# A change to a kernel

A Trainium2 kernel in Tile for eight cores. Each change is traced through the code before it is run; then its result is given, and at the end why.

## The inputs

From the reference program:

~~~python
D_MODEL = 4096
BATCH = 1
SEQ = 256
DEPTH = 1
PLE_DIM = 256
HEAD_DIM = 128
D_MIX = D_MODEL
D_GDN = D_MIX // 2
D_ATT = D_MIX - D_GDN
GDN_V_HEADS = D_GDN // HEAD_DIM
GDN_K_HEADS = GDN_V_HEADS // 2
GDN_KEY_DIM = GDN_K_HEADS * HEAD_DIM
CONV_WIDTH = 5
CONV_DIM = 2 * GDN_KEY_DIM + D_GDN
GDN_CHUNK = 64
ATT_HEADS = D_ATT // HEAD_DIM
DILATED_PATTERNS = ((128, 1), (512, 4), (2048, 16))
ROPE_THETA = 10000.0
LN_EPS = 1e-5
RMS_EPS = 1e-6
NEG_INF = -1e30
SPLITS = (GDN_KEY_DIM, GDN_KEY_DIM, D_GDN, D_GDN, 2 * GDN_V_HEADS, 2 * GDN_V_HEADS,
          D_ATT, D_ATT, D_ATT, D_ATT)
N_IN = sum(SPLITS)
SPLIT_POINTS = tuple(int(c) for c in np.cumsum(SPLITS)[:-1])
kernel_name = 'hybrid_gdn_dilated_attention_encoder_layer'
_first_inputs = setup_float32
_narrow_inputs = setup_float32
~~~

The reference program's inputs, by name, type and shape, before any split over the cores:

~~~text
x: bfloat16 [1, 256, 4096]
p: bfloat16 [1, 1, 256, 256]
w_in: bfloat16 [1, 4096, 14400]
conv_w: bfloat16 [1, 5, 4096]
a_log: bfloat16 [1, 2, 16]
dt_bias: bfloat16 [1, 2, 16]
gdn_norm_w: bfloat16 [1, 128]
w_out: bfloat16 [1, 4096, 4096]
ln1_g: bfloat16 [1, 4096]
ln1_b: bfloat16 [1, 4096]
w_ple_gate: bfloat16 [1, 4096, 4096]
w_ple_up: bfloat16 [1, 256, 4096]
ln2_g: bfloat16 [1, 4096]
ln2_b: bfloat16 [1, 4096]
~~~

## The kernel

This version passes the check below.

~~~python
import numpy as np
import ml_dtypes
import concourse.bass as bass
import concourse.tile as tile
from concourse import mybir
F32 = mybir.dt.float32
BF = mybir.dt.bfloat16
ACT = mybir.ActivationFunctionType
OP = mybir.AluOpType
AX = mybir.AxisListType
NC = 8
S = 256
D = 4096
KT = 32
ALPHA = 2.0 ** 0.25
LN_EPS = 1e-5
O_Q, O_K, O_V, O_Z, O_A = 0, 1024, 2048, 4096, 6144
O_QB, O_KB, O_VB, O_ZB = 6208, 8256, 10304, 12352
def input_shard_spec():
    w8 = ("core_a", "core_b", "hbm")
    return {
        "a_log": (None, None, w8),
        "dt_bias": (None, None, w8),
        "w_out": (None, None, w8),
        "w_ple_gate": (None, None, w8),
        "w_ple_up": (None, None, w8),
    }
def _consts():
    bf = ml_dtypes.bfloat16
    j = np.arange(128)[:, None]
    i = np.arange(128)[None, :]
    ident = (j == i)
    rot = np.zeros((128, 128))
    for d in range(64):
        rot[d + 64, d] = -1.0
        rot[d, d + 64] = 1.0
    up = (j <= i)
    lo = (j >= i)
    ones = np.ones((128, 128))
    bd32 = (j // 32 == i // 32)
    bd64 = (j // 64 == i // 64)
    parts = [ident, rot, up, ones, lo, ones]
    for d in range(2):
        st = (j < i) if d == 0 else (j > i)
        parts += [st & bd32, -1.0 * (st & bd64 & ~bd32), -1.0 * (st & ~bd64)]
    cb = np.concatenate([np.asarray(p, np.float32) for p in parts], axis=1).astype(bf)
    pos = np.arange(256, dtype=np.float32)
    inv = (1.0 / (np.float32(10000.0) ** (np.arange(64, dtype=np.float32) / 64))).astype(np.float32)
    ang = (pos[None, :] * inv[:, None]).astype(np.float32)
    cos = np.concatenate([np.cos(ang)] * 2, axis=0)
    sin = np.concatenate([np.sin(ang)] * 2, axis=0)
    sc = np.float32(128 ** -0.5)
    qi = np.arange(256)[:, None]
    kj = np.arange(256)[None, :]
    cnt = (np.abs(qi - kj) <= 64).astype(np.float32) + (qi % 4 == kj % 4) + (qi % 16 == kj % 16)
    msk = np.where(cnt > 0, np.log(np.maximum(cnt, 1)), -1e30).astype(np.float32)
    msk = msk.reshape(2, 128, 256).transpose(1, 0, 2).reshape(128, 512)
    cf = np.concatenate([cos * sc, sin * sc, cos, sin, msk], axis=1).astype(np.float32)
    sel = np.zeros((16, 256), np.float32)
    for r in range(8):
        sel[r * 2, 0:128] = 1.0 / D
        sel[r * 2 + 1, 128:256] = 1.0 / D
    return cb, cf, sel, ident.astype(np.float32).astype(bf)
def kernel(tc: tile.TileContext, ins: dict, outs: list) -> None:
    nc = tc.nc
    out = outs[0]
    cb_np, cf_np, sel_np, id_np = _consts()
    cb_d = nc.inline_tensor(cb_np, name="cbf")
    cf_d = nc.inline_tensor(cf_np, name="cfp")
    sel_d = nc.inline_tensor(sel_np, name="csel")
    id_d = nc.inline_tensor(id_np, name="cid")
    x, p, w_in, conv_w = ins["x"], ins["p"], ins["w_in"], ins["conv_w"]
    groups = [list(range(NC))]
    pid = nc.sync.partition_id()
    pidv = nc.vector.partition_id()
    from contextlib import ExitStack
    with ExitStack() as es:
        cp = es.enter_context(tc.sbuf_pool(name="const", bufs=1))
        wp = es.enter_context(tc.sbuf_pool(name="w", bufs=9))
        sp = es.enter_context(tc.sbuf_pool(name="work", bufs=1))
        pa = es.enter_context(tc.psum_pool(name="pa", bufs=2))
        pb = es.enter_context(tc.psum_pool(name="pb", bufs=4))
        pc = es.enter_context(tc.psum_pool(name="pc", bufs=2))
        def psa(shape, dt=F32):
            return pa.tile(shape, dt, name="acc", tag="acc")
        def psb(shape, dt=F32):
            return pb.tile(shape, dt, name="tmp", tag="tmp")
        def psc(shape, dt=F32):
            return pc.tile(shape, dt, name="att", tag="att")
        share = {"yall": ("xtok", 1), "gall": ("xtok", 1), "ofin": ("xT", 1), "tt": ("E", 1), "ah": ("Pm", 1), "t2": ("upo", 1),
                 "abw": ("E", 1), "abx": ("A1", 1), "xo": ("A0", 1), "tb": ("A1", 1), "tq": ("A2", 1), "cols0": ("P21", 2), "cols1": ("P21", 2), "rows0": ("P20", 2), "rows1": ("P20", 2), "wrm": ("wrm", 1), "t2b": ("ex", 2),
                 "t2t": ("pT", 1), "fin": ("zbs", 1),
                 "rstd": ("Pt0", 2), "nmr": ("Pt0", 2), "s1r2": ("Pt1", 2), "s1ga": ("Pt1", 2),
                 "mu": ("P20", 2), "var": ("P20", 2), "s2r2": ("P21", 2), "s2ga": ("P21", 2),
                 "rs": ("oT2", 1), "pTt": ("vT", 1),
                 "k2": ("k2", 1)}
        def st(shape, dt, name):
            tag, bufs = share.get(name, (name, 1))
            return sp.tile(shape, dt, name=name, tag=tag, bufs=bufs)
        ident_t = cp.tile([128, 128], BF, name="ident")
        nc.scalar.dma_start(out=ident_t[:], in_=id_d[:, :])
        ident = ident_t[:]
        one1 = cp.tile([128, 1], BF, name="one1")
        nc.vector.memset(one1[:], 1.0)
        wrm = cp.tile([128, 512], BF, name="wrm")
        nc.vector.memset(wrm[:], 0.0)
        def warm(t, n):
            for _ in range(n):
                last = nc.tensor.matmul(t[:], wrm[:, 0:128], wrm[:], start=True, stop=True)
            return last
        warm(psc([128, 512]), 7)
        xtok = st([128, 2, D], BF, "xtok")
        xv = x[0].rearrange("(b t) d -> t b d", t=128)
        def wchunk():
            return wp.tile([128, 4128], BF, name="wt", tag="wt")
        class W:
            def __init__(self, offs, width, parts=2):
                self.t = []
                for hf in range(2):
                    t = wchunk()[:, 0:4096].rearrange("p (k c) -> p k c", c=256)
                    self.t.append(t)
                self.offs, self.width, self.kk = offs, width, KT // parts
                self.parts = parts
            def load(self, i, only=None):
                k0 = i * self.kk
                t = self.t[k0 // 16]
                for n, o in enumerate(self.offs):
                    if only is not None and n != only:
                        continue
                    nc.sync.dma_start(
                        out=t[:, k0 % 16:k0 % 16 + self.kk, n * self.width:(n + 1) * self.width],
                        in_=w_in[0, k0 * 128:(k0 + self.kk) * 128, bass.ds(o, self.width)].rearrange("(k p) c -> p k c", p=128))
            def all(self):
                for i in range(self.parts):
                    self.load(i)
                return self
            def __call__(self, k, sl):
                return self.t[k // 16][:, k % 16, sl]
        w_v = W([pid * 256 + O_V], 256, parts=4)
        w_qk = W([pid * 128 + O_K, pid * 128 + O_Q], 128)
        for qd in range(4):
            nc.sync.dma_start(out=xtok[:, :, qd * 1024:(qd + 1) * 1024], in_=xv[:, :, qd * 1024:(qd + 1) * 1024])
            w_v.load(qd)
            if qd == 0:
                abw = st([128, 4, 64 + S], BF, "abw")
                wab, xs = abw[:, :, 0:64], abw[:, :, 64:64 + S]
                xo = st([128, 2, 512], BF, "xo")
                nc.sync.dma_start(out=xo[:], in_=xv[:, :, bass.ds(pid * 512, 512)])
                nc.sync.dma_start(out=wab, in_=w_in[0, bass.ds(pid * 512, 512), O_A:O_A + 64].rearrange("(k p) c -> p k c", p=128))
        cwr = st([5, 512], BF, "cwr")
        nc.sync.dma_start(out=cwr[:, 0:128], in_=conv_w[0, :, bass.ds(pid * 128, 128)])
        nc.sync.dma_start(out=cwr[:, 128:256], in_=conv_w[0, :, bass.ds(pid * 128 + 1024, 128)])
        nc.sync.dma_start(out=cwr[:, 256:512], in_=conv_w[0, :, bass.ds(pid * 256 + 2048, 256)])
        w_qk.load(0, only=0)
        w_qk.load(1, only=0)
        w_z = W([pid * 256 + O_Z], 256, parts=4).all()
        w_qk.load(0, only=1)
        cb = cp.tile([128, cb_np.shape[1]], BF, name="cb")
        nc.sync.dma_start(out=cb[:], in_=cb_d[:, :])
        w_qk.load(1, only=1)
        blk = lambda n, m=1: cb[:, n * 128:(n + m) * 128]
        rotm, up, upones, lo, ones = blk(1), blk(2), blk(2, 2), blk(4), blk(3)
        oneslo = blk(3, 2)
        mk = [[blk(6 + d * 3 + n) for n in range(3)] for d in range(2)]
        adt = st([128, 2, 4], BF, "adt")
        nc.gpsimd.dma_start(out=adt[:, 0, :], in_=ins["a_log"][0].rearrange("a b -> (a b)").partition_broadcast(128))
        nc.gpsimd.dma_start(out=adt[:, 1, :], in_=ins["dt_bias"][0].rearrange("a b -> (a b)").partition_broadcast(128))
        nwr = st([1, 128], BF, "nwr")
        nc.gpsimd.dma_start(out=nwr[:], in_=ins["gdn_norm_w"][:, :])
        lnr = st([64, 128], BF, "lnr")
        nc.gpsimd.dma_start(out=lnr[0:32, :], in_=ins["ln1_g"][0, :].rearrange("(k p) -> k p", p=128))
        nc.gpsimd.dma_start(out=lnr[32:64, :], in_=ins["ln1_b"][0, :].rearrange("(k p) -> k p", p=128))
        w_qb = W([pid * 256 + O_QB], 256).all()
        cf = cp.tile([128, cf_np.shape[1]], F32, name="cf")
        nc.sync.dma_start(out=cf[:], in_=cf_d[:, :])
        cosq, sinq, cosk, sink = [cf[:, n * 256:(n + 1) * 256] for n in range(4)]
        amask = cf[:, 1024:1536]
        xT = st([128, KT, S], BF, "xT")
        acc_v = [psa([128, S]) for _ in range(2)]
        for qd in range(4):
            for g in range(qd * 2, qd * 2 + 2):
                t = psb([128, 4, S], BF)
                for kk in range(4):
                    for b in range(2):
                        nc.tensor.transpose(t[:, kk, b * 128:(b + 1) * 128], xtok[:, b, (g * 4 + kk) * 128:(g * 4 + kk + 1) * 128], ident)
                if g % 2 == 0:
                    nc.vector.tensor_copy(xT[:, g * 4:(g + 1) * 4, :], t[:])
                else:
                    nc.scalar.copy(xT[:, g * 4:(g + 1) * 4, :], t[:])
            if qd == 1:
                t = psb([128, 4, S], BF)
                for kk in range(4):
                    for b in range(2):
                        nc.tensor.transpose(t[:, kk, b * 128:(b + 1) * 128], xo[:, b, kk * 128:(kk + 1) * 128], ident)
                nc.vector.tensor_copy(xs, t[:])
                abp = psb([128, 2, 64])
                for b in range(2):
                    for k in range(4):
                        nc.tensor.matmul(abp[:, b, :], xs[:, k, b * 128:(b + 1) * 128], wab[:, k, :], start=(k == 0), stop=(k == 3))
                abx = st([128, 2, NC, 16], F32, "abx")
                for b in range(2):
                    nc.vector.tensor_copy(abx[:, 0, :, b * 8:(b + 1) * 8].rearrange("p r (c h) -> p r c h", h=2), abp[:, b, :].rearrange("p (c r h) -> p r c h", r=NC, h=2))
                with tc.collective(replica_groups=groups, shared_outs=[abx[:, 1]], sems=1) as cc:
                    (recv,) = cc.sems
                    inc = cc.remote_dma_broadcast_einops(abx[:, 1], abx[:, 0], remote_sem=recv, rearrange="R p S f -> S p R f")
                    cc.wait_inc(recv, inc, acquire=[abx[:, 1]])
            for c in range(2):
                for k in range(qd * 8, qd * 8 + 8):
                    nc.tensor.matmul(acc_v[c][:], w_v(k, slice(c * 128, (c + 1) * 128)), xT[:, k, :], start=(k == 0), stop=(k == KT - 1))
        cwT = st([128, 4, 5], F32, "cwT")
        t = psb([128, 4, 8], BF)
        for n in range(4):
            nc.tensor.transpose(t[:, n, 0:5], cwr[:, n * 128:(n + 1) * 128], ident[0:5, 0:5])
        nc.vector.tensor_copy(cwT[:], t[:, :, 0:5])
        def proj_fm(wt, c):
            a = psa([128, S])
            for k in range(KT):
                nc.tensor.matmul(a[:], wt(k, slice(c * 128, (c + 1) * 128)), xT[:, k, :], start=(k == 0), stop=(k == KT - 1))
            return a
        ea = st([128, 4], F32, "ea")
        nc.scalar.activation(ea[:], adt[:, 0, :], ACT.Exp)
        qT = st([128, S], BF, "qT")
        kT_ = st([128, S], BF, "kT")
        vT = st([128, 2, S], BF, "vT")
        dsts = [qT[:], kT_[:], vT[:, 0, :], vT[:, 1, :]]
        def conv_silu(n, a):
            raw = sp.tile([128, S + 4], F32, name="raw", tag="raw", bufs=3)
            nc.gpsimd.memset(raw[:, 0:2], 0.0)
            nc.gpsimd.memset(raw[:, S + 2:S + 4], 0.0)
            rawc = nc.scalar.copy(raw[:, 2:S + 2], a[:])
            cv = sp.tile([128, S], F32, name="cv", tag="cv", bufs=2)
            nc.vector.tensor_scalar(cv[:], raw[:, 0:S], cwT[:, n, 0:1], None, OP.mult)
            for tp in range(1, 5):
                nc.vector.scalar_tensor_tensor(cv[:], raw[:, tp:tp + S], cwT[:, n, tp:tp + 1], cv[:], OP.mult, OP.add)
            th = sp.tile([128, S], F32, name="th", tag="th", bufs=2)
            nc.scalar.activation(th[:], cv[:], ACT.Tanh, scale=0.5)
            nc.vector.scalar_tensor_tensor(dsts[n], th[:], 1.0, cv[:], OP.add, OP.mult)
            return rawc.ins
        conv_silu(2, acc_v[0])
        conv_silu(3, acc_v[1])
        k_raw = conv_silu(1, proj_fm(w_qk, 0))
        abr = st([128, 2, 8], F32, "abr")
        nc.vector.tensor_reduce(abr[:].rearrange("p b f -> p (b f)"), abx[:, 1].rearrange("p r f -> p f r"), AX.X, OP.add)
        spi = st([128, 2, 8], F32, "spi")
        abv = abr[:].rearrange("p b (c h) -> p b c h", h=2)
        spv = spi[:].rearrange("p b (c h) -> p b c h", h=2)
        dtb = adt[:, 1, :].rearrange("p (d h) -> p d h", h=2)
        nc.vector.tensor_tensor(spv[:, :, 0:2, :], abv[:, :, 0:2, :], dtb.unsqueeze(1).to_broadcast([128, 2, 2, 2]), OP.add)
        nc.vector.tensor_scalar(spv[:, :, 2:4, :], abv[:, :, 2:4, :], -1.0, None, OP.mult)
        spe = st([128, 16], F32, "spe")
        spf = spi[:].rearrange("p b c -> p (b c)")
        with tc.issue_after(k_raw):
            nc.scalar.activation(spe[:], spf, ACT.Abs)
        nc.scalar.activation(spe[:], spe[:], ACT.Exp, scale=-1.0)
        lnin = st([128, 18], F32, "lnin")
        nc.vector.tensor_scalar(lnin[:, 0:16], spe[:], 1.0, None, OP.add)
        k2 = st([128, S], BF, "k2")
        nc.vector.tensor_tensor(k2[:], kT_[:], kT_[:], OP.mult)
        ssk = psb([128, 2])
        for b in range(2):
            nc.tensor.matmul(ssk[:, b:b + 1], k2[:, b * 128:(b + 1) * 128], one1[:], start=True, stop=True)
        nc.vector.tensor_scalar(lnin[:, 16:18], ssk[:], 4e-6, None, OP.add)
        lno = st([128, 18], F32, "lno")
        nc.scalar.activation(lno[:], lnin[:], ACT.Ln)
        spl, lnk = lno[:, 0:16], lno[:, 16:18]
        nk = st([128, 2], F32, "nk")
        nc.scalar.activation(nk[:], lnk, ACT.Exp, scale=0.5)
        sp_ = st([128, 2, 2, 4], F32, "sp_")
        nc.vector.scalar_tensor_tensor(sp_[:].rearrange("p b c h -> p (b c h)"), spf, 0.0, spl, OP.max, OP.add)
        gf = st([128, 2, 4], F32, "gf")
        ghl = st([128, 2, 2, 4], BF, "ghl")
        for b in range(2):
            nc.vector.scalar_tensor_tensor(gf[:, b, :], sp_[:, b, 0, :], -1.0, ea[:], OP.mult, OP.mult)
        nc.vector.tensor_copy(ghl[:, :, 0, :], gf[:])
        nc.vector.tensor_tensor(ghl[:, :, 1, :], gf[:], ghl[:, :, 0, :], OP.subtract)
        def silu2(a, dst):
            zz = sp.tile([128, S], F32, name="zz", tag="raw", bufs=3)
            nc.scalar.activation(zz[:], a[:], ACT.Tanh, scale=0.5)
            nc.vector.scalar_tensor_tensor(dst, zz[:], 1.0, a[:], OP.add, OP.mult)
        zs = st([128, 2, S], F32, "zs")
        for h in range(2):
            silu2(proj_fm(w_z, h), zs[:, h, :])
        conv_silu(0, proj_fm(w_qk, 1))
        gcol = psb([128, 2, 4])
        gcs = st([128, 2, 4], F32, "gcs")
        for blkj in range(2):
            for d in range(2):
                F = d
                hds = slice(d * 2, d * 2 + 2)
                mm = [(up if d == 0 else lo, blkj)]
                if blkj != F:
                    mm.append((ones, F))
                seq = [(m, lb, hl) for (m, lb) in mm for hl in range(2)]
                for n, (m, lb, hl) in enumerate(seq):
                    nc.tensor.matmul(gcol[:, blkj, hds], m, ghl[:, lb, hl, hds], start=(n == 0), stop=(n == len(seq) - 1))
        nc.vector.tensor_copy(gcs[:], gcol[:])
        ebias = st([128, 2, 4], F32, "ebias")
        for b in range(2):
            nc.vector.tensor_scalar(ebias[:, b, :], sp_[:, b, 1, :], lnk[:, b:b + 1], -1.0, OP.add, OP.mult)
        vtok = st([128, 2, 2, 128], BF, "vtok")
        t = psb([128, 2, 2, 128], BF)
        for b in range(2):
            for h in range(2):
                nc.tensor.transpose(t[:, b, h, :], vT[:, h, b * 128:(b + 1) * 128], ident)
        for b in range(2):
            nc.vector.tensor_scalar(vtok[:, b, :, :], t[:, b, :, :], nk[:, b:b + 1], None, OP.mult)
        E = st([128, 4, 2, S], BF, "E")
        for hd in range(4):
            d = hd // 2
            gr = psb([128, S])
            F = d
            for hl in range(2):
                lhs = ghl[:, F, hl, hd:hd + 1].to_broadcast([128, 128])
                nc.tensor.matmul(gr[:], lhs, upones if d == 0 else oneslo, start=(hl == 0), stop=False)
            for hl in range(2):
                lhs = ghl[:, 1 - F, hl, hd:hd + 1].to_broadcast([128, 128])
                sl = slice(128, 256) if d == 0 else slice(0, 128)
                nc.tensor.matmul(gr[:, sl], lhs, up if d == 0 else lo, start=False, stop=(hl == 1))
            ex = sp.tile([128, 2, S], F32, name="ex", tag="ex", bufs=2)
            for b in range(2):
                sl = slice(0, 256) if b == F else slice(b * 128, b * 128 + 128)
                nc.vector.tensor_scalar(ex[:, b, sl], gr[:, sl], gcs[:, b, hd:hd + 1], 0.0, OP.subtract, OP.min)
                nc.scalar.activation(E[:, hd, b, sl], ex[:, b, sl], ACT.Exp, bias=ebias[:, b, hd:hd + 1])
        q2 = st([128, S], BF, "q2")
        nc.scalar.activation(q2[:], qT[:], ACT.Square, scale=float(np.sqrt(0.065536)))
        kkp = psb([128, 4, 128])
        kqp = psb([128, 4, 128])
        for b in range(2):
            nc.tensor.matmul(kkp[:, 2 * b:2 * b + 2, :], kT_[:, b * 128:(b + 1) * 128], kT_[:], start=True, stop=True)
        for b in range(2):
            nc.tensor.matmul(kqp[:, 2 * b:2 * b + 2, :], kT_[:, b * 128:(b + 1) * 128], qT[:], start=True, stop=True)
        kk = st([128, 4, 128], BF, "kk")
        nc.scalar.copy(kk[:], kkp[:])
        kq = st([128, 4, 128], BF, "kq")
        nc.scalar.copy(kq[:], kqp[:])
        A = [st([128, 4, 2, 128], BF, f"A{n}") for n in range(3)]
        AFS = st([128, 4, 128], BF, "AFS")
        Pm = st([128, 4, 4, 128], BF, "Pm")
        for d in range(2):
            for n in range(3):
                km = sp.tile([128, 2, 128], BF, name="km", tag="km", bufs=4)
                nc.gpsimd.tensor_tensor(km[:], kk[:, 0:4:3, :], mk[d][n].unsqueeze(1).to_broadcast([128, 2, 128]), OP.mult)
                for h in range(2):
                    hd = d * 2 + h
                    Ev = E[:, hd, :, :].rearrange("p b (c i) -> p (b c) i", i=128)[:, 0:4:3, :]
                    nc.vector.tensor_tensor(A[n][:, hd, :, :], km[:], Ev, OP.mult)
            kqm = sp.tile([128, 2, 128], BF, name="kqm", tag="km", bufs=4)
            nc.gpsimd.tensor_tensor(kqm[:], kq[:, 0:4:3, :], (up if d == 0 else lo).unsqueeze(1).to_broadcast([128, 2, 128]), OP.mult)
            for h in range(2):
                hd = d * 2 + h
                F = d
                nc.vector.scalar_tensor_tensor(AFS[:, hd, :], kk[:, 1 if d == 0 else 2, :], -1.0, E[:, hd, F, (1 - F) * 128:(2 - F) * 128], OP.mult, OP.mult)
                o_ = 1 if d == 0 else 2
                nc.vector.tensor_tensor(Pm[:, hd, 0:4:3, :], kqm[:], E[:, hd, :, :].rearrange("p b (c i) -> p (b c) i", i=128)[:, 0:4:3, :], OP.mult)
                nc.vector.tensor_tensor(Pm[:, hd, o_, :], kq[:, o_, :], E[:, hd, F, (1 - F) * 128:(2 - F) * 128], OP.mult)
        cp_eng = [0]
        def evac(o, i, e=None):
            if (cp_eng[0] if e is None else e) % 2 == 0:
                nc.vector.tensor_copy(o, i)
            else:
                nc.scalar.copy(o, i)
            cp_eng[0] += 1
        P = A[0]
        Pc, Pt, Xc = [None] * 2, [None] * 2, [None] * 2
        for b in range(2):
            Pc[b] = [P[:, hd, b, :] for hd in range(4)]
            t = psb([128, 4, 128], BF)
            for hd in range(4):
                nc.tensor.transpose(t[:, hd, :], Pc[b][hd], ident)
            Pt[b] = sp.tile([128, 4, 128], BF, name="Pt", tag=f"Pt{b}", bufs=2)
            evac(Pt[b][:], t[:], b)
            Xc[b] = sp.tile([128, 4, 128], BF, name="Xc", tag=f"X{b}", bufs=2)
            for hd in range(4):
                nc.gpsimd.tensor_tensor(Xc[b][:, hd, :], ident, Pc[b][hd], OP.subtract)
        for lv in range(4):
            last = lv == 3
            for b in range(2):
                t1 = psb([128, 4, 128])
                for hd in range(4):
                    nc.tensor.matmul(t1[:, hd, :], Pc[b][hd], Pt[b][:, hd, :], start=True, stop=True)
                Pt2 = sp.tile([128, 4, 128], BF, name="Pt", tag=f"Pt{b}", bufs=2)
                evac(Pt2[:], t1[:], b)
                if not last:
                    t2 = psb([128, 4, 128])
                    for hd in range(4):
                        nc.tensor.matmul(t2[:, hd, :], Pt[b][:, hd, :], Pc[b][hd], start=True, stop=True)
                    P2 = sp.tile([128, 4, 128], BF, name="P2", tag=f"P2{b}", bufs=2)
                    evac(P2[:], t2[:], b + 1)
                    Pc[b] = [P2[:, hd, :] for hd in range(4)]
                Pt[b] = Pt2
            for b in range(2):
                t3 = psb([128, 4, 128])
                for hd in range(4):
                    nc.tensor.matmul(t3[:, hd, :], Pt[b][:, hd, :], Xc[b][:, hd, :], start=True, stop=True)
                X2 = sp.tile([128, 4, 128], BF, name="Xc", tag=f"X{b}", bufs=2)
                nc.vector.tensor_tensor(X2[:], t3[:], Xc[b][:], OP.add)
                Xc[b] = X2
        X = Xc
        def bl(hd, half):
            return half if hd < 2 else 1 - half
        def newv(nm):
            return sp.tile([128, 2, 128], BF, name=nm, tag="vv", bufs=8)
        class Stream:
            def __init__(self, d):
                self.d = d
            def mm(self, lhs, rhs, t=None, start=True, stop=True):
                if t is None:
                    t = psb([128, 2, 128])
                for h in range(2):
                    nc.tensor.matmul(t[:, h, :], lhs(self.d * 2 + h), rhs(h), start=start and h == 0, stop=stop and h == 1, skip_group_check=True)
                return t
            def ev(self, t, nm, o=None):
                if o is None:
                    o = newv(nm)
                if self.d == 0:
                    nc.vector.tensor_copy(o[:], t[:])
                else:
                    nc.scalar.copy(o[:], t[:])
                return lambda h: o[:, h, :]
        SS = [Stream(0), Stream(1)]
        dd = range(2)
        def t64(half, rhs, nm, outs=(None, None)):
            xl = lambda hd: X[bl(hd, half)][:, hd, :]
            t = [SS[d].mm(xl, rhs[d], stop=False) for d in dd]
            z = [SS[d].ev(t[d], "z") for d in dd]
            t2 = [SS[d].mm(lambda hd: A[1][:, hd, bl(hd, half), :], z[d]) for d in dd]
            r = [SS[d].ev(t2[d], "r") for d in dd]
            for d in dd:
                SS[d].mm(xl, r[d], t[d], start=False)
            return [SS[d].ev(t[d], nm, outs[d]) for d in dd]
        def minus(rhs, lhs, z, nm):
            t = [SS[d].mm(lambda hd: ident, rhs[d], stop=False) for d in dd]
            for d in dd:
                SS[d].mm(lhs, z[d], t[d], start=False)
            return [SS[d].ev(t[d], nm) for d in dd]
        def t128(half, rhs, nm):
            z = t64(half, rhs, "z64")
            dv = minus(rhs, lambda hd: A[2][:, hd, bl(hd, half), :], z, "d")
            o = st([128, 4, 128], BF, nm)
            return o, t64(half, dv, nm, [o[:, 0:2, :], o[:, 2:4, :]])
        vt = lambda b: (lambda h: vtok[:, b, h, :])
        yF, yFv = t128(0, [vt(0), vt(1)], "yF")
        rS = minus([vt(1), vt(0)], lambda hd: AFS[:, hd, :], yFv, "rS")
        yS, _ = t128(1, rS, "yS")
        w_kb = W([pid * 256 + O_KB], 256).all()
        w_vb = W([pid * 256 + O_VB], 256).all()
        w_zb = W([pid * 256 + O_ZB], 256).all()
        def wfull(src):
            ts = []
            for n in range(4):
                t = wchunk()[:, 0:4096].rearrange("p (k c) -> p k c", c=512)
                nc.sync.dma_start(out=t, in_=src[0, n * 1024:(n + 1) * 1024, :].rearrange("(k p) c -> p k c", p=128))
                ts.append(t)
            return ts
        wo = [None] * 4
        for n in range(4):
            t = wchunk()[:, 0:4096].rearrange("p (k c) -> p k c", c=512)
            nc.sync.dma_start(out=t, in_=ins["w_out"][0, n * 1024:(n + 1) * 1024, :].rearrange("(k p) c -> p k c", p=128))
            wo[n] = t
        g2r = st([32, 128], BF, "g2r")
        nc.sync.dma_start(out=g2r[:], in_=ins["ln2_g"][0, :].rearrange("(c p) -> c p", p=128))
        ptok = st([128, 2, 256], BF, "ptok")
        nc.sync.dma_start(out=ptok[:], in_=p[0, 0].rearrange("(b t) k -> t b k", t=128))
        wup = st([128, 2, 512], BF, "wup")
        nc.sync.dma_start(out=wup[:], in_=ins["w_ple_up"][0].rearrange("(k p) c -> p k c", p=128))
        sel = cp.tile([16, 256], F32, name="sel")
        nc.sync.dma_start(out=sel[:], in_=sel_d[:, :])
        wg = wfull(ins["w_ple_gate"])
        gb4 = wchunk()
        nc.gpsimd.memset(gb4[:], 0.0)
        for n in range(4):
            nc.sync.dma_start(out=gb4[n:n + 1, 0:D], in_=ins["ln2_g" if n < 2 else "ln2_b"][:, :])
        nwT = st([128, 1], F32, "nwT")
        gT = st([128, 64], F32, "gT")
        t = psb([128, 66], BF)
        nc.tensor.transpose(t[:, 0:64], lnr[:], ident[0:64, 0:64])
        nc.vector.tensor_copy(gT[:], t[:, 0:64])
        t = psb([128, 2], BF)
        nc.tensor.transpose(t[:, 0:1], nwr[:], ident[0:1, 0:1])
        nc.vector.tensor_scalar(nwT[:], t[:, 0:1], 0.5, None, OP.mult)
        op_ = psb([128, 2, S])
        for h in range(2):
            Pv = lambda hd: Pm[:, hd, :, :].rearrange("p (b c) i -> p b (c i)", b=2)
            nc.tensor.matmul(op_[:, h, :], yF[:, h, :], Pv(h)[:, 0, :], start=True, stop=False)
            nc.tensor.matmul(op_[:, h, :], yF[:, 2 + h, :], Pv(2 + h)[:, 1, :], start=False, stop=False)
            nc.tensor.matmul(op_[:, h, 128:256], yS[:, h, :], Pv(h)[:, 1, 128:256], start=False, stop=False)
            nc.tensor.matmul(op_[:, h, 0:128], yS[:, 2 + h, :], Pv(2 + h)[:, 0, 0:128], start=False, stop=True)
        oT = st([128, 2, S], F32, "oT")
        nc.vector.tensor_copy(oT[:], op_[:])
        o2 = st([128, 2, S], BF, "o2")
        nc.scalar.activation(o2[:], oT[:], ACT.Square)
        ms = psb([128, 2, S])
        for h in range(2):
            nc.tensor.matmul(ms[:, h, :], ones, o2[:, h, :], start=True, stop=False)
            nc.tensor.matmul(ms[:, h, :], ones, q2[:], start=False, stop=True)
        rs = st([128, 2, S], F32, "rs")
        nc.vector.tensor_scalar(rs[:], ms[:], 1.0 / 128, 512e-6 * 4e-6, OP.mult, OP.add)
        nc.scalar.activation(rs[:], rs[:], ACT.Ln)
        nc.scalar.activation(rs[:], rs[:], ACT.Exp, scale=-0.5)
        on = st([128, 2, S], F32, "on")
        nc.vector.scalar_tensor_tensor(on[:], oT[:], nwT[:], rs[:], OP.mult, OP.mult)
        yall = st([128, 2, NC, 2, S], BF, "yall")
        def gather(dst, src):
            with tc.collective(replica_groups=groups, shared_outs=[dst], sems=1) as cc:
                (recv,) = cc.sems
                inc = cc.remote_dma_broadcast_einops(dst, src, remote_sem=recv, repeat="R p f -> S p R f")
                cc.wait_inc(recv, 16, acquire=[dst])
        yg = st([128, 2, S], BF, "yg")
        nc.vector.tensor_tensor(yg[:], on[:], zs[:], OP.mult)
        gather(yall[:, 0].rearrange("p r h s -> p r (h s)"), yg[:].rearrange("p h s -> p (h s)"))
        qr = st([128, 2, S], BF, "qr")
        kr = st([128, 2, S], BF, "kr")
        for (wt, dst, cs, sn) in ((w_qb, qr, cosq, sinq), (w_kb, kr, cosk, sink)):
            for h in range(2):
                a = proj_fm(wt, h)
                rb = sp.tile([128, S], BF, name="rb", tag="rb", bufs=2)
                nc.scalar.copy(rb[:], a[:])
                t = psc([128, S])
                nc.tensor.matmul(t[:], rotm, rb[:], start=True, stop=True)
                c1 = sp.tile([128, S], F32, name="c1", tag="cv", bufs=2)
                nc.vector.tensor_tensor(c1[:], a[:], cs, OP.mult)
                c2 = sp.tile([128, S], F32, name="c2", tag="th", bufs=2)
                nc.vector.tensor_tensor(c2[:], t[:], sn, OP.mult)
                nc.vector.tensor_tensor(dst[:, h, :], c1[:], c2[:], OP.add)
        vb = st([128, 2, 256], BF, "vb")
        for b in range(2):
            a = psa([128, 256])
            for k in range(KT):
                nc.tensor.matmul(a[:], xT[:, k, b * 128:(b + 1) * 128], w_vb(k, slice(0, 256)), start=(k == 0), stop=(k == KT - 1))
            nc.scalar.copy(vb[:, b, :], a[:])
        mx = st([128, 4], F32, "mx")
        nmx = st([128, 4], F32, "nmx")
        den = st([128, 4], F32, "den")
        rden = st([128, 4], F32, "rden")
        pT = st([128, 2, 2, S], BF, "pT")
        es_ = []
        for h in range(2):
            for qt in range(2):
                n = h * 2 + qt
                t = psc([128, S])
                nc.tensor.matmul(t[:], qr[:, h, qt * 128:(qt + 1) * 128], kr[:, h, :], start=True, stop=True)
                lg = sp.tile([128, S], F32, name="lg", tag="lg", bufs=4)
                nc.vector.tensor_tensor_reduce(lg[:], t[:], amask[:, qt * 256:(qt + 1) * 256], 1.0, -3e38, OP.add, OP.max, mx[:, n:n + 1])
                nc.vector.tensor_scalar(nmx[:, n:n + 1], mx[:, n:n + 1], -1.0, None, OP.mult)
                e = sp.tile([128, S], BF, name="e", tag="e", bufs=4)
                nc.scalar.activation(e[:], lg[:], ACT.Exp, bias=nmx[:, n:n + 1], accum_out=den[:, n:n + 1])
                nc.vector.reciprocal(rden[:, n:n + 1], den[:, n:n + 1])
                nc.vector.tensor_scalar(e[:], e[:], rden[:, n:n + 1], 0.5, OP.mult, OP.mult)
                es_.append(e)
        for h in range(2):
            t = psc([128, 2, S], BF)
            for qt in range(2):
                for b in range(2):
                    nc.tensor.transpose(t[:, b, qt * 128:(qt + 1) * 128], es_[h * 2 + qt][:, b * 128:(b + 1) * 128], ident)
            evac(pT[:, h], t[:])
        pTt = st([128, 2, S], BF, "pTt")
        t = psb([128, 2, S], BF)
        for kk in range(2):
            for b in range(2):
                nc.tensor.transpose(t[:, kk, b * 128:(b + 1) * 128], ptok[:, b, kk * 128:(kk + 1) * 128], ident)
        nc.vector.tensor_copy(pTt[:], t[:])
        zbs = st([128, 2, S], F32, "zbs")
        for h in range(2):
            silu2(proj_fm(w_zb, h), zbs[:, h, :])
        ya = st([128, 2, S], BF, "ya")
        for h in range(2):
            t = psc([128, S])
            for b in range(2):
                nc.tensor.matmul(t[:], vb[:, b, h * 128:(h + 1) * 128], pT[:, h, b, :], start=(b == 0), stop=(b == 1))
            nc.vector.tensor_tensor(ya[:, h, :], t[:], zbs[:, h, :], OP.mult)
        gather(yall[:, 1].rearrange("p r h s -> p r (h s)"), ya[:].rearrange("p h s -> p (h s)"))
        upT = st([128, 4, S], F32, "upT")
        for c in range(4):
            t = psb([128, S])
            for kk in range(2):
                nc.tensor.matmul(t[:], wup[:, kk, c * 128:(c + 1) * 128], pTt[:, kk, :], start=(kk == 0), stop=(kk == 1))
            nc.scalar.mul(upT[:, c, :], t[:], 0.5)
        g2T = st([128, 32], BF, "g2T")
        t = psb([128, 32], BF)
        nc.tensor.transpose(t[:], g2r[:], ident[0:32, 0:32])
        nc.vector.tensor_copy(g2T[:], t[:])
        dg = wchunk()[:, 0:4096].rearrange("p (k e) -> p k e", e=128)
        for k in range(0, KT, 4):
            nc.vector.tensor_tensor(dg[:, k:k + 4, :], ident.unsqueeze(1).to_broadcast([128, 4, 128]), g2T[:, k:k + 4].unsqueeze(2).to_broadcast([128, 4, 128]), OP.mult)
        go = st([128, 4], F32, "go")
        bo = st([128, 4], F32, "bo")
        nc.vector.tensor_copy(go[:], gT[:, bass.ds(pidv * 4, 4)])
        nc.vector.tensor_copy(bo[:], gT[:, bass.ds(pidv * 4 + 32, 4)])
        accs = [psa([128, S]) if n < 2 else psb([128, S]) for n in range(4)]
        for hf in (0, 1):
            for c in range(4):
                for k in range(16):
                    nc.tensor.matmul(accs[c][:], wo[hf * 2 + k // 8][:, k % 8, c * 128:(c + 1) * 128], yall[:, hf, k // 2, k % 2, :], start=(hf == 0 and k == 0), stop=(hf == 1 and k == 15))
        tt = st([128, 4, S], F32, "tt")
        tb = st([128, 4, S], BF, "tb")
        tq = st([128, 4, S], BF, "tq")
        uall = []
        for hp in range(2):
            ub = sp.tile([128, 2, 258], BF, name="ub", tag="ub", bufs=2)
            for c2 in range(2):
                c = hp * 2 + c2
                nc.vector.scalar_tensor_tensor(tt[:, c, :], xT[:, bass.ds(pidv * 4 + c, 1), :].rearrange("p a s -> p (a s)"), ALPHA, accs[c][:], OP.mult, OP.add)
                nc.scalar.mul(ub[:, c2, 2:258], tt[:, c, :], go[:, c:c + 1])
                nc.gpsimd.tensor_copy(ub[:, c2, 0:1], go[:, c:c + 1])
                nc.gpsimd.tensor_copy(ub[:, c2, 1:2], bo[:, c:c + 1])
            ua = wchunk()[:].rearrange("p (r f) -> p r f", r=NC)
            uall.append(ua.rearrange("p r (h s) -> p r h s", h=2))
            if hp == 0:
                gather(ua, ub[:].rearrange("p h s -> p (h s)"))
        oh = st([128, 3], BF, "oh")
        nc.gpsimd.memset(oh[:], 0.0)
        nc.gpsimd.memset(oh[:, 1:2], 1.0)
        r = psb([2, S])
        for c in range(4):
            nc.vector.tensor_copy(tb[:, c, :], tt[:, c, :])
            nc.scalar.activation(tq[:, c, :], tt[:, c, :], ACT.Square)
            for n, src in enumerate((tb, tq)):
                nc.tensor.matmul(r[:], oh[:, 1 - n:3 - n], src[:, c, :], start=(n == 0 and c == 0), stop=(n == 1 and c == 3))
        rows2 = st([2, S], F32, "s1r2")
        nc.vector.tensor_copy(rows2[:], r[:])
        ga = st([16, S], F32, "s1ga")
        with tc.collective(replica_groups=groups, shared_outs=[ua, ga[:]], sems=2) as cc:
            rc0, rc1 = cc.sems
            cc.remote_dma_broadcast_einops(ua, ub[:].rearrange("p h s -> p (h s)"), remote_sem=rc0, repeat="R p f -> S p R f")
            cc.remote_dma_broadcast_einops(ga[:], rows2[:], remote_sem=rc1, repeat="R p f -> S (R p) f")
            cc.wait_inc(rc0, 16, acquire=[ua])
            cc.wait_inc(rc1, 16, acquire=[ga[:]])
        tld = st([128, 1], F32, "tld")
        nc.scalar.activation(tld[:], one1[:], ACT.Sqrt)
        ga_ = st([128, 4], F32, "ga_")
        ba_ = st([128, 4], F32, "ba_")
        nc.vector.tensor_scalar(ga_[:], go[:], ALPHA, None, OP.mult)
        nc.vector.tensor_scalar(ba_[:], bo[:], ALPHA, None, OP.mult)
        for c in range(4):
            nc.scalar.mul(tt[:, c, :], tt[:, c, :], ga_[:, c:c + 1])
        ohd = st([128, 3], BF, "ohd")
        nc.gpsimd.memset(ohd[:], 1.0 / D)
        nc.gpsimd.memset(ohd[:, 0:1], -1.0 / D)
        gacc = [psc([128, 258]) if n < 2 else psa([128, 258]) for n in range(4)]
        def gate_mm(hp, c, sl=slice(0, 258)):
            for r in range(NC):
                for h in range(2):
                    k = r * 4 + hp * 2 + h
                    mm = nc.tensor.matmul(gacc[c][:, sl], wg[k // 8][:, k % 8, c * 128:(c + 1) * 128], uall[hp][:, r, h, sl], start=(hp == 0 and r == 0 and h == 0), stop=(hp == 1 and r == 7 and h == 1), skip_group_check=True)
            return mm
        gate_mm(0, 0)
        gate_mm(0, 1)
        stp = psb([128, 2, S])
        for n in range(2):
            sel_mm = nc.tensor.matmul(stp[:, n, :], sel[:, n * 128:128 + n * 128], ga[:], start=True, stop=True)
        mu = st([128, S], F32, "mu")
        nc.vector.tensor_copy(mu[:], stp[:, 0, :])
        var = st([128, S], F32, "var")
        nc.vector.tensor_tensor(var[:], mu[:], mu[:], OP.mult)
        nc.vector.tensor_tensor(var[:], stp[:, 1, :], var[:], OP.subtract)
        nc.vector.tensor_scalar(var[:], var[:], 0.0, LN_EPS, OP.max, OP.add)
        rstd = st([128, S], F32, "rstd")
        nc.scalar.activation(rstd[:], var[:], ACT.Sqrt)
        nc.scalar.activation(tld[:], one1[:], ACT.Tanh)
        nc.vector.reciprocal(rstd[:], rstd[:])
        nmr = st([128, S], F32, "nmr")
        nc.vector.scalar_tensor_tensor(nmr[:], mu[:], -1.0, rstd[:], OP.mult, OP.mult)
        ah = st([128, 4, S], F32, "ah")
        for c in range(4):
            ml = sp.tile([128, S], F32, name="ml", tag="cv", bufs=2)
            nc.gpsimd.tensor_scalar(ml[:], nmr[:], ga_[:, c:c + 1], ba_[:, c:c + 1], OP.mult, OP.add)
            nc.vector.tensor_tensor(ah[:, c, :], tt[:, c, :], rstd[:], OP.mult)
            nc.vector.tensor_tensor(ah[:, c, :], ah[:, c, :], ml[:], OP.add)
        HALF = [slice(0, 128), slice(128, 256)]
        ITEMS = [(0, slice(0, 256)), (1, slice(0, 256)), (2, slice(0, 256)), (3, HALF[0]), (3, HALF[1])]
        t2bt = st([128, 4, S], BF, "t2b")
        t2b = [t2bt[:, c, sl] for c, sl in ITEMS]
        last = {}
        def q(fn, *a, **kw):
            eng = fn.__self__
            with ExitStack() as o:
                if eng in last:
                    o.enter_context(tc.issue_after(last[eng]))
                r = fn(*a, **kw)
            last[eng] = r.ins
            return r
        V, A, T = nc.vector, nc.scalar, nc.tensor
        with tc.issue_after(sel_mm.ins):
            gate_mm(0, 2)
            gate_mm(0, 3)
            for c in range(3):
                gate_mm(1, c)
            gate_mm(1, 3, slice(0, 130))
            last[T] = gate_mm(1, 3, slice(130, 258)).ins
        gallt = st([128, 4, NC * S], BF, "gall")
        gall = [gallt[:, n].rearrange("p (r s) -> p r s", r=NC) for n in range(3)]
        gall += [gallt[:, 3, n * 1024:(n + 1) * 1024].rearrange("p (r s) -> p r s", r=NC) for n in range(2)]
        st2 = [psb([128, 3]) for _ in range(2)]
        dmy = psb([128, 512])
        def dummies(n):
            for _ in range(n):
                q(T.matmul, dmy[:], wrm[:, 0:128], wrm[:], start=True, stop=True)
        dummies(6)
        sall = [st([128, NC, 3], F32, f"sall{b}") for b in range(2)]
        sloc = [st([128, 3], F32, f"sloc{b}") for b in range(2)]
        cols = [st([128, 128], BF, f"cols{b}") for b in range(2)]
        for b in range(2):
            nc.gpsimd.memset(cols[b][:], 0.0)
        cgb, hb, gps, tqs = {}, {}, {}, {}
        def p1a(n):
            c, sl = ITEMS[n]
            if n < 4:
                cgb[c] = sp.tile([128, 2], F32, name="cgb", tag="cgb", bufs=2)
                q(V.tensor_copy, cgb[c][:], gacc[c][:, 0:2])
                hb[c] = sp.tile([128, 1], F32, name="hb", tag="hb", bufs=2)
                nc.gpsimd.tensor_scalar(hb[c][:], cgb[c][:, 1:2], 0.5, None, OP.mult)
            gps[n] = sp.tile([128, S], F32, name="gp", tag="lg", bufs=4)[:, 0:sl.stop - sl.start]
            q(V.tensor_tensor, gps[n], gacc[c][:, 2 + sl.start:2 + sl.stop], rstd[:, sl], OP.mult)
        def p1b(n):
            c, sl = ITEMS[n]
            q(V.scalar_tensor_tensor, gps[n], nmr[:, sl], cgb[c][:, 0:1], gps[n], OP.mult, OP.add)
            q(A.activation, gps[n], gps[n], ACT.Tanh, bias=hb[c][:], scale=0.5)
        def p2(n):
            c, sl = ITEMS[n]
            q(V.scalar_tensor_tensor, gps[n], gps[n], 1.0, upT[:, c, sl], OP.add, OP.mult)
            q(V.tensor_tensor, t2b[n], gps[n], ah[:, c, sl], OP.add)
            tqs[n] = sp.tile([128, S], BF, name="t2q", tag="e", bufs=4)[:, 0:sl.stop - sl.start]
        def sq(n):
            q(A.activation, tqs[n], t2b[n], ACT.Square)
        def stats(n):
            c, sl = ITEMS[n]
            for b in range(2):
                if HALF[b].start < sl.start or HALF[b].stop > sl.stop:
                    continue
                ts_ = slice(HALF[b].start - sl.start, HALF[b].stop - sl.start)
                for src, m in ((t2b[n], slice(0, 2)), (tqs[n], slice(2, 3))):
                    q(T.matmul, st2[b][:, m], src[:, ts_], ohd[:, m], start=c == 0 and m.start == 0, stop=c == 3 and m.start == 2, skip_group_check=True)
        p1a(0)
        p1b(0)
        for n in range(3):
            p1a(n + 1)
            p2(n)
            p1b(n + 1)
            sq(n)
        p1a(4)
        p1b(4)
        p2(3)
        sq(3)
        p2(4)
        sq(4)
        stats(0)
        stats(1)
        dummies(3)
        stats(2)
        dummies(1)
        stats(3)
        q(V.tensor_copy, sloc[0][:], st2[0][:])
        dummies(1)
        stats(4)
        dummies(2)
        q(V.tensor_copy, sloc[1][:], st2[1][:])
        pieces = [(gall[0], t2b[0]), (gall[1], t2b[1]), (gall[2], t2b[2]), (gall[3], t2b[3]), (sall[0][:], sloc[0][:]), (gall[4], t2b[4]), (sall[1][:], sloc[1][:])]
        with tc.collective(replica_groups=groups, shared_outs=[dst for dst, _ in pieces], sems=len(pieces)) as cc:
            for n, (dst, src) in enumerate(pieces):
                cc.remote_dma_broadcast_einops(dst, src, remote_sem=cc.sems[n], repeat="R p f -> S p R f")
            for n, (dst, src) in enumerate(pieces):
                cc.wait_inc(cc.sems[n], 16, acquire=[dst])
        ofin = st([128, 2, D], BF, "ofin")
        NPRE = 7
        aps = {}
        def pre(n, cs=range(4)):
            b, r = divmod(n, NC)
            if n not in aps:
                aps[n] = (psa, psc, psa, psc, psb, psb, psb)[n % 7]([128, 4, 128])
            for c in cs:
                lhsT = gall[c][:, r, HALF[b]] if c < 3 else gall[3 + b][:, r, :]
                q(T.matmul, aps[n][:, c, :], lhsT, dg[:, r * 4 + c, :], start=c == 0, stop=False, skip_group_check=True)
        ss = [st([128, 3], F32, f"ss{b}") for b in range(2)]
        v2 = [st([128, 1], F32, f"v2{b}") for b in range(2)]
        sd = [st([128, 1], F32, f"sd{b}") for b in range(2)]
        r2 = [st([128, 1], F32, f"rr2{b}") for b in range(2)]
        rows = [st([128, 128], BF, f"rows{b}") for b in range(2)]
        def chain_a(b):
            q(V.tensor_reduce, ss[b][:], sall[b][:].rearrange("p r k -> p k r"), AX.X, OP.add)
            nmu, mu2, msq = ss[b][:, 0:1], ss[b][:, 1:2], ss[b][:, 2:3]
            q(V.scalar_tensor_tensor, v2[b][:], nmu, mu2, msq, OP.mult, OP.add)
            q(V.tensor_copy, cols[b][:, 0:1], nmu)
            q(V.tensor_scalar, v2[b][:], v2[b][:], 0.0, LN_EPS, OP.max, OP.add)
            q(V.tensor_tensor, cols[b][:, 1:2], nmu, cols[b][:, 0:1], OP.subtract)
        def chain_b(b):
            q(A.activation, sd[b][:], v2[b][:], ACT.Sqrt)
            q(A.activation, cols[b][:, 2:3], v2[b][:], ACT.Sqrt)
        def chain_c(b):
            q(V.tensor_tensor, cols[b][:, 3:4], sd[b][:], cols[b][:, 2:3], OP.subtract)
            q(V.reciprocal, r2[b][:], sd[b][:])
        def chain_d(b):
            q(T.transpose, tT[:, b, :], cols[b][:], ident)
        def chain_e(b):
            q(V.tensor_copy, rows[b][:], tT[:, b, :])
        def k4(n):
            b, r = divmod(n, NC)
            q(T.matmul, aps[n][:], rows[b][:], gb4[:, r * 512:(r + 1) * 512], start=False, stop=True, skip_group_check=True)
        def fin(n):
            b, r = divmod(n, NC)
            sl = slice(r * 512, (r + 1) * 512)
            av = aps[n][:].rearrange("p c e -> p (c e)")
            if r % 2 == 0 or n == 3:
                q(A.activation, ofin[:, b, sl], av, ACT.Copy, scale=r2[b][:])
            else:
                q(V.tensor_scalar, ofin[:, b, sl], av, r2[b][:], None, OP.mult)
            if n > 1:
                sl = slice((r - 1) * 512, (r + 1) * 512)
            if r % 2 or n < 2:
                nc.sync.dma_start(out=out[0, b * 128:(b + 1) * 128, sl], in_=ofin[:, b, sl])
        for c in range(4):
            for n in range(NPRE):
                pre(n, [c])
        tT = psb([128, 2, 128], BF)
        chain_a(0)
        chain_b(0)
        chain_c(0)
        chain_d(0)
        chain_e(0)
        chain_a(1)
        for n in range(6):
            k4(n)
        fin(0)
        chain_b(1)
        fin(1)
        chain_c(1)
        chain_d(1)
        k4(6)
        for n in range(2, 6):
            fin(n)
            if n == 4:
                chain_e(1)
        pre(7)
        k4(7)
        pre(8)
        fin(6)
        fin(7)
        for n in range(8, 16):
            if n < 15:
                pre(n + 1)
            k4(n)
            fin(n)
~~~

## The check

Each version is built for the chip and then run in the instruction-level simulator with its race detector on. The run must end, and the outputs must be finite and agree with the reference within bounds. A version can fail by a data race, a semaphore race, a deadlock, NaN or inf, wrong values, a read of memory that it has not written, or a refusal by the build. The simulator fills memory that was never written with NaN and refuses most reads of bytes that still belong to an earlier tile. Tile gives a tile its slot at its first write; tiles of one tag take their slots in the order in which the code first writes them, while other ready work may be reordered; a deadlock over slots is found when the kernel is built. The race detector takes semaphore waits and drains, with what follows from them, as order. Queue order serves between TensorE's matmuls and transposes, except in the row-tile case below; on another engine it does not order a compute instruction's write after an earlier compute instruction's read, whatever the distance. It also counts as data races, when nothing orders them, two engines on one PSUM bank and 32-partition quadrant, reads included; two matmuls from different row tiles of one tiling mode into one bank and quadrant; and two Pool instructions in which different Q7 cores both read or both write the same 16 partitions, the cores being counted from each operand's start partition. A wait on an engine's compute instruction covers its earlier compute instructions. Most reads of SBUF or PSUM bytes last written under another tensor's name are refused, padding included.

## Change 1, to the kernel above

~~~diff
--- before.py
+++ after.py
@@ -625,8 +625,6 @@
             cc.remote_dma_broadcast_einops(ga[:], rows2[:], remote_sem=rc1, repeat="R p f -> S (R p) f")
             cc.wait_inc(rc0, 16, acquire=[ua])
             cc.wait_inc(rc1, 16, acquire=[ga[:]])
-        tld = st([128, 1], F32, "tld")
-        nc.scalar.activation(tld[:], one1[:], ACT.Sqrt)
         ga_ = st([128, 4], F32, "ga_")
         ba_ = st([128, 4], F32, "ba_")
         nc.vector.tensor_scalar(ga_[:], go[:], ALPHA, None, OP.mult)
@@ -655,17 +653,17 @@
         nc.vector.tensor_tensor(var[:], stp[:, 1, :], var[:], OP.subtract)
         nc.vector.tensor_scalar(var[:], var[:], 0.0, LN_EPS, OP.max, OP.add)
         rstd = st([128, S], F32, "rstd")
-        nc.scalar.activation(rstd[:], var[:], ACT.Sqrt)
-        nc.scalar.activation(tld[:], one1[:], ACT.Tanh)
-        nc.vector.reciprocal(rstd[:], rstd[:])
+        nc.scalar.activation(rstd[:], var[:], ACT.Ln)
+        nc.scalar.activation(rstd[:], rstd[:], ACT.Exp, scale=-0.5)
         nmr = st([128, S], F32, "nmr")
         nc.vector.scalar_tensor_tensor(nmr[:], mu[:], -1.0, rstd[:], OP.mult, OP.mult)
         ah = st([128, 4, S], F32, "ah")
+        ah_ops = {}
         for c in range(4):
             ml = sp.tile([128, S], F32, name="ml", tag="cv", bufs=2)
-            nc.gpsimd.tensor_scalar(ml[:], nmr[:], ga_[:, c:c + 1], ba_[:, c:c + 1], OP.mult, OP.add)
+            nc.scalar.activation(ml[:], nmr[:], ACT.Identity, scale=ga_[:, c:c + 1], bias=ba_[:, c:c + 1])
             nc.vector.tensor_tensor(ah[:, c, :], tt[:, c, :], rstd[:], OP.mult)
-            nc.vector.tensor_tensor(ah[:, c, :], ah[:, c, :], ml[:], OP.add)
+            (nc.vector if c == 0 else nc.gpsimd).tensor_tensor(ah[:, c, :], ah[:, c, :], ml[:], OP.add)
         HALF = [slice(0, 128), slice(128, 256)]
         ITEMS = [(0, slice(0, 256)), (1, slice(0, 256)), (2, slice(0, 256)), (3, HALF[0]), (3, HALF[1])]
         t2bt = st([128, 4, S], BF, "t2b")
@@ -690,12 +688,13 @@
         gallt = st([128, 4, NC * S], BF, "gall")
         gall = [gallt[:, n].rearrange("p (r s) -> p r s", r=NC) for n in range(3)]
         gall += [gallt[:, 3, n * 1024:(n + 1) * 1024].rearrange("p (r s) -> p r s", r=NC) for n in range(2)]
-        st2 = [psb([128, 3]) for _ in range(2)]
+        st2t = psb([128, 2, 4])
+        st2 = [st2t[:, b, 0:3] for b in range(2)]
         dmy = psb([128, 512])
         def dummies(n):
             for _ in range(n):
                 q(T.matmul, dmy[:], wrm[:, 0:128], wrm[:], start=True, stop=True)
-        dummies(6)
+        dummies(3)
         sall = [st([128, NC, 3], F32, f"sall{b}") for b in range(2)]
         sloc = [st([128, 3], F32, f"sloc{b}") for b in range(2)]
         cols = [st([128, 128], BF, f"cols{b}") for b in range(2)]
@@ -729,7 +728,7 @@
                     continue
                 ts_ = slice(HALF[b].start - sl.start, HALF[b].stop - sl.start)
                 for src, m in ((t2b[n], slice(0, 2)), (tqs[n], slice(2, 3))):
-                    q(T.matmul, st2[b][:, m], src[:, ts_], ohd[:, m], start=c == 0 and m.start == 0, stop=c == 3 and m.start == 2, skip_group_check=True)
+                    q(T.matmul, st2[b][:, m], src[:, ts_], ohd[:, m], start=c == 0 and b == 0 and m.start == 0, stop=c == 3 and b == 1 and m.start == 2, skip_group_check=True)
         p1a(0)
         p1b(0)
         for n in range(3):
@@ -743,17 +742,6 @@
         sq(3)
         p2(4)
         sq(4)
-        stats(0)
-        stats(1)
-        dummies(3)
-        stats(2)
-        dummies(1)
-        stats(3)
-        q(V.tensor_copy, sloc[0][:], st2[0][:])
-        dummies(1)
-        stats(4)
-        dummies(2)
-        q(V.tensor_copy, sloc[1][:], st2[1][:])
         pieces = [(gall[0], t2b[0]), (gall[1], t2b[1]), (gall[2], t2b[2]), (gall[3], t2b[3]), (sall[0][:], sloc[0][:]), (gall[4], t2b[4]), (sall[1][:], sloc[1][:])]
         with tc.collective(replica_groups=groups, shared_outs=[dst for dst, _ in pieces], sems=len(pieces)) as cc:
             for n, (dst, src) in enumerate(pieces):
@@ -807,9 +795,26 @@
                 sl = slice((r - 1) * 512, (r + 1) * 512)
             if r % 2 or n < 2:
                 nc.sync.dma_start(out=out[0, b * 128:(b + 1) * 128, sl], in_=ofin[:, b, sl])
-        for c in range(4):
-            for n in range(NPRE):
-                pre(n, [c])
+        early = (1, 3, 4, 5, 0, 2)
+        for n in early:
+            pre(n, [0])
+        stats(0)
+        stats(1)
+        for n in early:
+            pre(n, [1])
+        stats(2)
+        dummies(1)
+        stats(3)
+        q(V.tensor_copy, sloc[0][:], st2[0])
+        dummies(1)
+        stats(4)
+        q(V.tensor_copy, sloc[1][:], st2[1])
+        for n in early:
+            pre(n, [2])
+        pre(6, range(3))
+        for n in range(NPRE):
+            pre(n, [3])
+        dummies(1)
         tT = psb([128, 2, 128], BF)
         chain_a(0)
         chain_b(0)
~~~

### Trace

1. The diff, in order.
 - `tld` and its `Sqrt` preload go.
 - `rstd` becomes `Ln` then `Exp` with scale -0.5, and the `Tanh` preload and the `reciprocal` go.
 - `ml` moves from Pool to ScalarE `Identity`. The `ah` add moves to Pool for c = 1..3. `ah_ops = {}` is unused.
 - The two `st2` tiles become one PSUM tile `st2t` [128,2,4], tag `tmp`. `dummies(6)` becomes 3.
 - `start`/`stop` in `stats` are set once for both halves.
 - The block of `stats`, `dummies` and the two `sloc` copies leaves its place between `sq(4)` and `pieces`.
 - The block comes back after `fin` is defined, interleaved with `pre` over `early = (1, 3, 4, 5, 0, 2)`.

2. `rstd`. The line before it is `nc.vector.tensor_scalar(var[:], var[:], 0.0, LN_EPS, OP.max, OP.add)`, so var is at least 1e-5. exp(-0.5 ln var) is 1/sqrt(var), finite. The second activation works in place on one tile, so the dependency is tracked. `tld` has no other reader. Closed.

3. `ml` and `ah`. Does ScalarE accept these operands? The Trainium skill's ScalarE page says an ACTIVATE computes func(scale*in+bias) with scale and bias as [128,1] per-partition pointers; `ga_[:, c:c+1]` and `ba_[:, c:c+1]` are those, written by VectorE before the loop. Nothing here is PSUM, so the Pool add on `ah` (SBUF, fp32) is legal. All its operands start at partition 0, so each Q7 core stays on its own 16 partitions. `ml` has two buffers of tag `cv`; the third first write waits for the reader of the first. `p2` reads `ah` later and Tile orders it. Closed.

4. `st2t` and the accumulation bits. Tile is 32 bytes per partition in one bank. stats(0), item (0, 0:256): b=0, m 0:2 has start True and clears the bank's bits; b=0, m 2:3 finds a clear bit and overwrites; b=1, m 0:2 and 2:3 overwrite likewise. stats(1) and stats(2) add. stats(3), item (3, 0:128), takes b=0 only; stats(4) takes b=1 only and its last matmul has stop True. Does one half's start clear the other half's sums? Only one start exists, and it is first in TensorE order, since `q` chains TensorE. Sums stand.

5. Bank conflict between `q(V.tensor_copy, sloc[0][:], st2[0])` and stats(4), which writes the same bank. Both go through the tile `st2t`, and Tile serializes two engines on one bank of a tensor, so stats(4) waits for the copy. The copy happens before the group's stop; `skip_group_check=True` is passed, and `has_written` is unaffected by a VectorE read. Closed.

6. Slots of `tmp`, four buffers. First writes in order: `stp`, then `dmy` at dummies(3), then aps[4] and aps[5] in the first `early` round, then `st2t` at stats(0), then aps[6] at `pre(6, range(3))`, then `tT`. `stp` is finished once mu and var are made, before p1a uses rstd. So live at stats(0): `dmy`, aps[4], aps[5], `st2t`, four. aps[6] needs a release: `st2t`'s last reader is the `sloc[1]` copy, traced before `pre(6, ...)`. `tT` takes `dmy`'s slot after the last `dummies(1)`. For `acc` and `att`: aps[1] and aps[3] follow gacc[0] and gacc[1], aps[0] and aps[2] follow gacc[2] and gacc[3], whose last readers are p1a calls traced earlier. No cycle over slots.

7. `pre` itself. aps[n] is [128,4,128] fp32, one bank. For each n, c=0 starts and c=1,2,3 overwrite cleared columns. Order for n=6 is 0,1,2, then 3 in the last loop; for n=0..5 it is rounds 0, 1, 2, then 3. All four c are present before `k4`. Closed.

8. The moved block. Who writes `sloc` before it is read? The tiles are created by `sloc = [st([128, 3], F32, f"sloc{b}") for b in range(2)]`; creation writes nothing, and names `sloc0` and `sloc1` are not in `share`, so each has its own tag with one buffer. Old order: stats, then `q(V.tensor_copy, sloc[0][:], st2[0][:])`, stats(4), `q(V.tensor_copy, sloc[1][:], st2[1][:])`, then `pieces`. New order: `sq(4)`, then at once `pieces = [... (sall[0][:], sloc[0][:]), (gall[4], t2b[4]), (sall[1][:], sloc[1][:])]`.

9. Following the collective. Its loop is unchanged: `cc.remote_dma_broadcast_einops(dst, src, remote_sem=cc.sems[n], repeat="R p f -> S p R f")`. Trips n=0..3 read t2b[0..3], written by p2(0..3). Trip n=4 reads sloc[0]; trip n=5 reads t2b[4], written by p2(4); trip n=6 reads sloc[1]. Then seven `wait_inc` of 16 follow. The block that writes sloc is traced only after `def fin`, beyond this `with`.

10. Could Tile hold trips 4 and 6 back until the copies? Tile derives RAW, WAR and WAW from the traced access history. At trip 4 no write of `sloc0` has been traced, so no RAW edge arises; the later copy gets a WAR edge behind the send instead. No manual dependency in the diff says otherwise. `early` pre calls read gall[0], acquired in that same collective, so the stats also follow it on TensorE through `q`.

11. What the send then reads. `sloc0` has no first write before its read, so the source holds nothing that the kernel has written: 128 partitions of 12 bytes. Were the run to go on, sall would carry NaN, and chain_a would reduce it into `ss`, which goes into every output element through `cols` and `rows`. The unwritten read comes before that, on every schedule and core.

12. Weighing. Steps 2 to 7 leave no fault. Steps 8 to 11 give a certain one: sends of `sloc[0]` and `sloc[1]` precede their only writes. A NaN in the output would be its consequence; a build refusal or a hang over the slotless tile is possible but rests on builder behaviour not printed. The forecast is a read of memory never written.

Verdict before the run: it reads memory that it has not written, or goes out of bounds (chance of passing: 4 in 100).

### Result

The version read memory that it had not written, or went out of bounds.

~~~text
concourse.bass_interp.WorkerFailure: Worker process crashed during simulation: 1 (exit code 1), 2 (exit code 1), 3 (exit code 1), 4 (exit code 1), 6 (exit code 1), 7 (exit code 1)
Worker 1 raised RuntimeError: Attempt to read data for sbuf tensor sloc0_1923 (id: 227) accessed memory that's uninitialized
(The other workers' errors are in this exception's `raised`, and on stderr.)
~~~

## Trying a fix

Steps 8 to 11 found this fault. The message's sloc0_1923 is the tile `sloc[0]`, sent before its only writer; worker 1 names it, and `sloc[1]` has the same slip. Both copies, with the `stats` calls that feed them, must be traced before `pieces`.

~~~diff
--- before.py
+++ after.py
@@ -743,4 +743,13 @@
         p2(4)
         sq(4)
+        stats(0)
+        stats(1)
+        stats(2)
+        dummies(1)
+        stats(3)
+        q(V.tensor_copy, sloc[0][:], st2[0])
+        dummies(1)
+        stats(4)
+        q(V.tensor_copy, sloc[1][:], st2[1])
         pieces = [(gall[0], t2b[0]), (gall[1], t2b[1]), (gall[2], t2b[2]), (gall[3], t2b[3]), (sall[0][:], sloc[0][:]), (gall[4], t2b[4]), (sall[1][:], sloc[1][:])]
         with tc.collective(replica_groups=groups, shared_outs=[dst for dst, _ in pieces], sems=len(pieces)) as cc:
@@ -799,15 +808,6 @@
         for n in early:
             pre(n, [0])
-        stats(0)
-        stats(1)
         for n in early:
             pre(n, [1])
-        stats(2)
-        dummies(1)
-        stats(3)
-        q(V.tensor_copy, sloc[0][:], st2[0])
-        dummies(1)
-        stats(4)
-        q(V.tensor_copy, sloc[1][:], st2[1])
         for n in early:
             pre(n, [2])
~~~

Both sends now follow their copies, so Tile makes each send wait for its write. Tag `tmp` now sees `dmy`, `st2t`, aps[4], aps[5], aps[6], `tT`: four live at most, since `st2t` is released before aps[6] and `dmy` before `tT`. The early read of the open group in `st2t` and the moved ScalarE and Pool work have not yet been checked to the end; both look ordered. Chance of passing: 91 in 100.

The patched version passed the check.

The run confirms the order: with both copies traced before the sends, the check passes; the patched version was not run on a chip. The patch cures the fault, but gives up the change's interleaving of `stats` with the `early` rounds of `pre`. "must be traced before `pieces`" is too strong: only the sends at n=4 and n=6 need the copies, so sending those two pieces after the copies is another place to mend.

## Why change 1 failed

The deciding rule is that Tile's dependencies follow the traced access history: a write traced after a read can only be ordered behind it. Before the change, both `sloc` copies stood above `pieces`, so each send had a write to wait for.

A chip's output would be wrong too: the code sends whatever SBUF held, and those values reach the scale of the output. Not run on a chip.

The trace in hindsight. The forecast was right, and by the right cause: steps 8 to 11 decided it.

Step 6 gives the order of first writes of the failing version. That version was built and failed only in simulation, and a deadlock over slots is found when the kernel is built, so step 6's order has no slot cycle. The patched version first writes `st2t` before aps[4] and aps[5], and its build shows none for that order either. The patched version's pass also covers the shared `st2t` bank and the new `ml` and `ah` engines of steps 3 to 5 in the simulator. Step 12's NaN was not reached.

To carry over. When a block that produces a small tile is moved later, find every send or other reader of that tile left behind: Tile gives no edge from a write that is traced after the read.
